# A change to a kernel

A Trainium2 kernel in raw Bass. Each change is traced through the code before it is run; then its result is given, and at the end why.

## The inputs

From the reference program:

~~~python
D_MODEL = 1024
BATCH = 1
SEQ = 512
DEPTH = 2
N_MIXERS = 2
N_POOL_GROUPS = 4
POOL_GROUP = D_MODEL // N_POOL_GROUPS
POOL_WINDOWS = (2, 4, 8, 16)
N_HEADS = 16
QK_NOPE = 64
QK_ROPE = 32
V_HEAD = 64
Q_LORA = D_MODEL // 4
KV_LORA = D_MODEL // 8
ROPE_THETA = 10000.0
D_FF = 11 * D_MODEL // 4
Q_BLOCK = 128
EPS = 1e-6
N_MOD = 9
N_POOL_LAYERS = (DEPTH + 1) // 2
N_MLA_LAYERS = DEPTH // 2
ATTN_SCALE = (QK_NOPE + QK_ROPE) ** -0.5
HEAD_DIM = 64
SB_HEADS = 8
SB_WIDTH = SB_HEADS * HEAD_DIM
NSA_HEADS = 8
NSA_KV_HEADS = 2
NSA_GROUP = NSA_HEADS // NSA_KV_HEADS
NSA_WIDTH = NSA_HEADS * HEAD_DIM
NSA_KV_WIDTH = NSA_KV_HEADS * HEAD_DIM
NSA_BRANCHES = 3
CMP_LEN = 32
CMP_STRIDE = 16
CMP_HIDDEN = 256
SEL_BLOCK = 64
SEL_TOP_N = 8
WINDOW = 512
NORM_EPS = 1e-6
FORCED_BONUS = 1e4
NEG_INF = -1e30
N_IN = 4 * SB_WIDTH + NSA_WIDTH + 6 * NSA_KV_WIDTH + NSA_BRANCHES * NSA_HEADS + NSA_WIDTH + 2 * D_MODEL
_drawn_inputs = setup_inputs
def setup_inputs(seed=0):
    out = dict(first_inputs(seed))
    for name, value in second_inputs(seed + 1).items():
        if name != "x":
            out[name + "_2"] = value
    return out
def setup_inputs(seed=0):
    import zlib
    import numpy as np
    out = dict(_drawn_inputs(seed))
    spreads = {}
    factors = {'pool_b': 3.956,
     'mla_q_norm': 6.183,
     'norm_g_2': 8.0,
     'q_norm_g_2': 8.0,
     'k_norm_g_2': 8.0,
     'cmp_pe_2': 8.0,
     'cmp_b1_2': 8.0}
    for name, (base, spread) in spreads.items():
        noise = np.random.default_rng([zlib.crc32(name.encode()), seed]).standard_normal(out[name].shape)
        drawn = base * np.exp(spread * noise) if base else spread * noise
        out[name] = __import__('jax').numpy.asarray(drawn.astype(out[name].dtype))
    for name, factor in factors.items():
        out[name] = (out[name] * factor).astype(out[name].dtype)
    return out
~~~

## The kernel

This version passes the check below. Parts that the changes do not touch are left out, as marked.

~~~python
from contextlib import ExitStack
import numpy as np
import concourse.bass as bass
from concourse import mybir
ALU = mybir.AluOpType
ACT = mybir.ActivationFunctionType
AXX = mybir.AxisListType.X
F32 = mybir.dt.float32
F32R = mybir.dt.float32r
I32 = mybir.dt.int32
P = 128
D = 1024
S = 512
NC = D // P
FF = 2816
NF = FF // P
UNIT = NC * P
RAW, RING, LEAD = 2, 4, 2
HEADS = 16
EPS = 1e-6
ATTN_SCALE = 96 ** -0.5
# ... lines 22 to 28 left out
        self.sem, self.values, self.planned, self.given = sem, {}, 0, 0
    def plan(self, *labels):
        for label in labels:
            assert label not in self.values, label
            self.planned += 1
            self.values[label] = self.planned
    def plan_loop(self, label, total):
        self.values[label] = self.planned
        self.planned += total
    def at(self, label):
        return self.values[label]
    def give(self, instruction, label):
        self.given += 1
        assert self.values[label] == self.given, (label, self.values[label], self.given)
        instruction.then_inc(self.sem, 1)
# ... lines 44 to 48 left out
        self.engine, self.sem, self.n = engine, sem, 0
    def link(self, instruction):
        instruction.then_inc(self.sem, 1)
        self.n += 1
    def sync(self):
        self.engine.wait_ge(self.sem, self.n)
# ... lines 55 to 59 left out
        self.at, self.n = {}, 0
    def add(self, name, n):
        self.at[name] = self.n
# ... lines 63 to 73 left out
def kernel_program(nc, stream, ada, xT, params, consts, constsr, pool_band, mla_rope, rope_cst,
                   pos, w2, out, NU):
    col = param_columns()
    with ExitStack() as ctx:
        top = [(nc.sbuf_base + 63) // 64 * 64]
        def at(name, shape, dt=F32):
            size = 4 * int(np.prod(shape[1:]))
            made = nc.alloc_sbuf_tensor_at(name, shape, dt, offset=top[0])
            top[0] += (size + 31) // 32 * 32
            return made
# ... lines 84 to 87 left out
        sq_base = top[0]
# ... lines 89 to 92 left out
        ta = at("ta", [P, 2, S])
        tb = at("tb", [P, 2, S])
# ... lines 95 to 107 left out
        region = top[0]
        top[0] = h_base
        y_ffn = at("y_ffn", [P, NC, S])
        top[0] = h_base
        pt2_hi = at("pt2_hi", [P, 2, 4, S], F32R)
        pt2_lo = at("pt2_lo", [P, 2, 4, S], F32R)
        top[0] = region
# ... lines 115 to 119 left out
        top[0] = region
# ... lines 121 to 126 left out
        psum = ctx.enter_context(nc.psum_tensor("psum", [P, 8, S], F32))
        def sem(name):
            return ctx.enter_context(nc.semaphore(name))
# ... lines 130 to 134 left out
        stage_loaded = sem("stage_loaded")
        hi_ready, lo_ready = sem("hi_ready"), sem("lo_ready")
# ... lines 137 to 140 left out
        prod = Signal(sem("products"))
        evac = Signal(sem("evacuated"))
        evac_hi = Signal(sem("evacuated_hi"))
        sq_ready = Signal(sem("squares"))
        sums = Signal(sem("sums"))
# ... lines 146 to 149 left out
        scaled = Signal(sem("scaled"))
        part_hi = Signal(sem("part_hi"))
        h_ready = Signal(sem("h_ready"))
        value = Signal(sem("values"))
        ysum.plan("start")
        own = {}
        def bank(g):
            return psum[:, g % 4]
        class Cursor:
            u, g, last_norm = 0, 4, None
        cur = Cursor()
        evac.plan(*[("g", g) for g in range(4)])
        def plan_unit(*groups):
            prod.plan(("u", cur.u))
            for g in groups:
                prod.values[("g", g)] = prod.planned
            cur.u += 1
# ... lines 167 to 183 left out
        def plan_pre(L, split=True):
# ... lines 185 to 238 left out
        def split_hi(act, u):
            if u >= NU:
                return
            act.wait_ge(raw_loaded[u % RAW], 16 * (u // RAW + 1))
            if u >= RING:
                act.wait_ge(prod.sem, prod.at(("u", u - RING)))
            act.activation(w_hi[:, u % RING], raw[:, u % RAW], ACT.Copy).then_inc(hi_ready, 1)
        def split_lo(dve, u):
            if u >= own["by_gpsimd"]:
                return
            dve.wait_ge(hi_ready, u + 1)
            dve.tensor_tensor(w_lo[:, u % RING], raw[:, u % RAW], w_hi[:, u % RING].bitcast(F32),
                              ALU.subtract).then_inc(lo_ready, 1)
# ... lines 252 to 274 left out
        def three_passes(pe, dst, weights, moving, first=True, last=True, skip=False):
            n, total = 0, 3 * len(weights)
            for wi, mi in ((0, 0), (1, 0), (0, 1)):
                for w, m in zip(weights, moving):
                    mm = pe.matmul(dst, w[wi], m[mi], start=(first and n == 0),
                                   stop=(last and n == total - 1), skip_group_check=skip)
                    n += 1
            return mm
        def unit_blocks(u, blocks, width=P):
            s = u % RING
            return [(w_hi[:, s, b * width:(b + 1) * width], w_lo[:, s, b * width:(b + 1) * width])
                    for b in blocks]
        def chunks_of(hi, lo, ks):
            return [(hi[:, k], lo[:, k]) for k in ks]
        def free_bank(pe, g):
            pe.wait_ge(evac.sem, evac.at(("g", g - 4)))
# ... lines 291 to 313 left out
        def norm_act(act, L, sources, n_of, width=S):
# ... lines 315 to 323 left out
        def root_act(act, L, n_of, width=S):
            if own[L, "before"] is not None:
                act.wait_ge(rstd_ready.sem, rstd_ready.at(own[L, "before"]))
            std_ready.give(act.activation(std[:, :width], psum[:, 7, :width], ACT.Sqrt,
                                          scale=1.0 / n_of, bias=eps[:, 0:1]), L)
        def norm_pe(pe, L, n, matrix, width=S):
            if own[L, "before"] is not None:
                pe.wait_ge(std_ready.sem, std_ready.at(own[L, "before"]))
# ... lines 332 to 336 left out
        def norm_dve(dve, L, width=S):
# ... lines 338 to 342 left out
            pe.wait_ge(std_ready.sem, std_ready.at(own[L, "before"]))
            sums.give(pe.matmul(psum[:, 7], ones[:], std[:], start=True, stop=True), L)
        def pre_act(act, L, before, shift=None, split=True, norm=True):
# ... lines 346 to 357 left out
        def pre_dve(dve, own_order, L, gains, scale=None, shift=None, split=True, norm=True):
# ... lines 359 to 537 left out
        def ffn_dve(dve, own_order, L, gains, mods, segments, j2):
# ... lines 539 to 542 left out
            def pair(i, q, j, rows):
# ... lines 544 to 558 left out
                dve.tensor_tensor(a_lo[:, f, :].rearrange("p a n -> p (a n)"), tb[:, s],
                                  a_hi[:, f, :].bitcast(F32).rearrange("p a n -> p (a n)"),
                                  ALU.subtract).then_inc(evac.sem, 1)
# ... lines 562 to 592 left out
        def pool_pe(pe, L):
            norm_pe(pe, (L, "pre"), NC, ones[:])
            u, g = own[L, "u"], own[L, "g"]
            for group in range(4):
                pair, half = divmod(group, 2)
                s = (u + pair) % RING
                pe.wait_ge(lo_ready, u + pair + 1)
                pe.wait_ge(h_ready.sem, h_ready.at((L, 2 * group + 1)))
                ws = [tuple(w[:, s, 512 * half + 256 * k:512 * half + 256 * k + 256] for w in (w_hi, w_lo))
                      for k in range(2)]
                for t in range(4):
                    tok = slice(t * P, (t + 1) * P)
                    if half == 0:
                        free_bank(pe, g + 4 * pair + t)
                    mm = three_passes(pe, bank(g + 4 * pair + t)[:, 256 * half:256 * half + 256],
                                      [(h_hi[:, 2 * group + k, tok], h_lo[:, 2 * group + k, tok]) for k in range(2)],
                                      ws, first=(half == 0), last=(half == 1), skip=True)
# ... lines 610 to 612 left out
            pe.wait_ge(h_ready.sem, h_ready.at((L, "band")))
            for c in range(NC):
# ... lines 615 to 617 left out
                for t in range(4):
                    q0, q1 = max(0, t * P - EDGE), min(S, (t + 1) * P + EDGE)
                    kind = (0, 1, 1, 2)[t]
# ... lines 621 to 654 left out
        def pool_dve(dve, own_order, L, gains):
            pre_dve(dve, own_order, L, gains(0), scale=4, shift=3)
            dve.wait_ge(part_hi.sem, part_hi.at((L, "band")))
# ... lines 658 to 687 left out
        def softmax_pe(pe, L, A, extra):
            last = 4 * A["tasks"]
# ... lines 690 to 722 left out
        def values_pe(pe, L, A, t, passes):
            g, first, final, dst = A["group"](t)
# ... lines 725 to 728 left out
            rows = A["rows"](t)
# ... lines 730 to 739 left out
        def softmax_act(act, L, A, extra):
            last = 4 * A["tasks"]
            def hi(k):
                t, i = divmod(k, 4)
                act.wait_ge(turned.sem, turned.at((L, k)))
                if i == 0 and t >= A["slots"]:
                    act.wait_ge(prod.sem, prod.at(("pv", L, t - A["slots"])))
                rows = A["rows"](t)
# ... lines 748 to 767 left out
        def softmax_dve(dve, order, L, A, extra):
            last = 4 * A["tasks"]
            def maximum(k):
# ... lines 771 to 773 left out
                dve.wait_ge(scores.sem, scores.at((L, k)))
# ... lines 775 to 778 left out
            def scale(k):
# ... lines 780 to 788 left out
            def lo(k):
                t, i = divmod(k, 4)
                dve.wait_ge(turned_hi.sem, turned_hi.at((L, k)))
                rows = A["rows"](t)
# ... lines 793 to 807 left out
        scores = Signal(sem("scores"))
# ... lines 809 to 814 left out
        def evac_split_act(act, g, hi, factor=1.0):
            act.wait_ge(prod.sem, prod.at(("g", g)))
            evac_hi.give(act.activation(hi, bank(g), ACT.Copy, scale=factor), g)
        def evac_split_dve(dve, g, hi, lo, factor=1.0):
            dve.wait_ge(evac_hi.sem, evac_hi.at(g))
# ... lines 820 to 846 stand in the diff
            u, g = cur.u, cur.g
            own[L, "u"], own[L, "g"] = u, g
            plan_pre(L)
            own[L, "loaded"] = 16 * (stage_loads[0] + 3)
            stage_loads[0] += 3
            for k in range(4):
                plan_unit(cur.g)
# ... lines 854 to 857 left out
            for c in range(2):
                scaled.plan((L, "cq", c))
                part_hi.plan((L, "cq", c))
                h_ready.plan((L, "cq", c))
# ... lines 862 to 870 stand in the diff
            for c in range(4):
                if c == 3:
                    plan_unit(cur.g)
                else:
# ... lines 875 to 921 stand in the diff
            plan_ynorm((L, "post"))
            for n in range(NC):
                plan_unit(cur.g)
                evac.plan(("g", cur.g))
# ... lines 926 to 1012 stand in the diff
            dense_first(pe, L, u, g)
            for k in range(2, 4):
                dense(pe, u + k, g + k)
# ... lines 1016 to 1053 stand in the diff
            act.wait_ge(scaled.sem, scaled.at(label))
            part_hi.give(act.activation(hi, src, ACT.Copy, scale=factor), label)
        def split_value_dve(dve, label, src, hi, lo):
            dve.wait_ge(part_hi.sem, part_hi.at(label))
            h_ready.give(dve.tensor_tensor(lo, src, hi.bitcast(F32), ALU.subtract), label)
        def mla_act(act, order, L, before):
            u, g = own[L, "u"], own[L, "g"]
            act.wait_ge(x_ready.sem, x_ready.at((before, 0)))
            act.dma_start(mrope[:], mla_rope).then_inc(stage_loaded, 16)
            act.dma_start(mconst[:, 0], consts[:, IDENT * P:(IDENT + 1) * P]).then_inc(stage_loaded, 16)
            act.dma_start(mconst[:, 1], consts[:, PERM32 * P:(PERM32 + 1) * P]).then_inc(stage_loaded, 16)
            pre_act(act, L, before, 12)
            for k in range(4):
                split_hi(act, u + k + LEAD)
            norm_act(act, (L, "nq"), [(lat[:, c], (evac.sem, evac.at(("g", g + c)))) for c in range(2)], 256)
            norm_act(act, (L, "nkv"), [(lat[:, 2], (evac.sem, evac.at(("g", g + 2))))], P)
# ... lines 1070 to 1090 stand in the diff
            split_hi(act, u + 1)
            out_act(act, L, u, g, y_ffn)
        def out_act(act, L, u, g, y):
            q0, y0 = sq_ready.at((L, "post")), ysum.at((L, "post"))
            preload(act, ACT.Sqrt)
            for n in range(NC):
                split_hi(act, u + n + LEAD)
# ... lines 1098 to 1103 left out
        def rotate_dve(dve, order, label, src, cos, sin, swapped, dst):
            order.step(dve.tensor_tensor(dst, src, cos, ALU.mult))
            dve.wait_ge(sums.sem, sums.at(label))
            order.step(dve.tensor_tensor(std[:, :dst.shape[1]], swapped, sin, ALU.mult))
            scaled.give(dve.tensor_tensor(dst, dst, std[:, :dst.shape[1]], ALU.add), label)
        def mla_dve(dve, order, L, gains):
            u, g = own[L, "u"], own[L, "g"]
            pre_dve(dve, order, L, gains(0), scale=13, shift=12)
            for k in range(4):
                split_lo(dve, u + k + LEAD)
# ... lines 1114 to 1119 stand in the diff
                scaled.give(dve.scalar_tensor_tensor(out=ta[:, c], in0=lat[:, c], scalar=par[:, qn + c:qn + c + 1],
                                                     in1=rstd[:], op0=ALU.mult, op1=ALU.mult), (L, "cq", c))
            for c in range(2):
                split_value_dve(dve, (L, "cq", c), ta[:, c], cq_hi[:, c], cq_lo[:, c])
            dve.wait_ge(h_ready.sem, h_ready.at((L, "cq", 1)))
            norm_dve(dve, (L, "nkv"))
# ... lines 1126 to 1157 stand in the diff
            split_lo(dve, u + 1)
            out_dve(dve, L, u, g, y_ffn)
            post_dve(dve, order, L, y_ffn, gains(1), 14, 1.0)
        def out_dve(dve, L, u, g, y):
            q0, y0 = sq_ready.at((L, "post")), ysum.at((L, "post"))
            ysum.give(dve.memset(std[:], 0.0), ((L, "post"), "zero"))
            for n in range(NC):
                split_lo(dve, u + n + LEAD)
# ... lines 1166 to 1170 left out
        top[0] = region
# ... lines 1172 to 1189 left out
        top[0] = hybrid
        cload = at("cload", [P, NCONSTR, P])
        top[0] = hybrid
# ... lines 1193 to 1217 left out
        top[0] = pt_base
# ... lines 1219 to 1223 left out
        top[0] = rope_base
        pt1.append([at("pt1b_hi", [P, 13, P], F32R), at("pt1b_lo", [P, 13, P], F32R)])
        assert top[0] <= kc_base
        top[0] = mod_base
# ... lines 1228 to 1230 left out
        top[0] = pt_base
# ... lines 1232 to 1234 left out
        top[0] = after_q
# ... lines 1236 to 1246 left out
        MERGE = []
# ... lines 1248 to 1253 left out
        for kind, _, _ in MERGE:
# ... lines 1255 to 1267 left out
        def plan_hybrid(l):
            L = ("hy", l)
            def group():
                cur.g += 1
                return cur.g - 1
# ... lines 1273 to 1372 left out
            for k in range(96):
                for f in merge_ends(k):
                    kind, i, unit = MERGE[f]
# ... lines 1376 to 1400 left out
        def natural_pe(pe, u, g, per_unit, width, units_of):
            for t in range(4):
                free_bank(pe, g + t)
            for m in range(units_of):
                pe.wait_ge(lo_ready, u + m + 1)
                s = (u + m) % RING
                ks = range(per_unit * m, min(per_unit * (m + 1), NC))
                for t in range(4):
                    tok = slice(t * P, (t + 1) * P)
                    mm = three_passes(
# ... lines 1411 to 1413 left out
                        first=(m == 0), last=(m == units_of - 1))
# ... lines 1415 to 1708 left out
                pe.wait_ge(scaled.sem, scaled.at((L, "rot", n - 2)))
# ... lines 1710 to 1726 left out
                dve.wait_ge(sums.sem, sums.at((L, "rot", n - 2)))
                dve.wait_ge(scaled.sem, scaled.at((L, "rot", n - 2)))
# ... lines 1729 to 1735 left out
                dve.wait_ge(h_ready.sem, h_ready.at((L, "rot", n - 2)))
            dst = tb[:, n % 2, 0:w]
            order.step(dve.tensor_tensor(dst, ta[:, n % 2, 0:w], rcos[:, off:off + w], ALU.mult))
            dve.wait_ge(sums.sem, sums.at((L, "rot", n)))
            order.step(dve.tensor_tensor(pn[:, 0, 0:w], psum[:, 4 + n % 2, 0:w], rsin[:, off:off + w],
                                         ALU.mult))
            scaled.give(dve.tensor_tensor(dst, dst, pn[:, 0, 0:w], ALU.add), (L, "rot", n))
# ... lines 1743 to 1804 left out
            pe.wait_ge(h_ready.sem, h_ready.at((L, "rot", 6)))
# ... lines 1806 to 1954 left out
        def hybrid_dve(dve, order, l):
# ... lines 1956 to 1962 left out
            for c in range(8):
                split_lo(dve, u + c + LEAD)
                hi, lo = ((ya_hi, ya_lo) if c < 4 else (ka_hi, ka_lo))
# ... lines 1966 to 1968 left out
            for t in range(4):
                dve.wait_ge(evac_hi.sem, evac_hi.at(g + 8 + t))
# ... lines 1971 to 1989 left out
            for s in range(14):
# ... lines 1991 to 1996 left out
                elif s < 10:
                    kv, side = divmod(s - 6, 2)
# ... lines 1999 to 2008 left out
            for t in range(4):
                dve.wait_ge(evac_hi.sem, evac_hi.at(g + 14 + t))
# ... lines 2011 to 2022 left out
            for kv in range(2):
                pe_col = col.at["cmp_pe"] + 32 * l + 16 * kv
                dve.wait_ge(h_ready.sem, h_ready.at((L, "rot", 6 if kv else 5)))
                if kv == 0:
                    dve.wait_ge(sums.sem, sums.at((L, "rot", 5)))
                else:
                    dve.wait_ge(prod.sem, prod.at(("g", g - 1)))
                for side in range(2):
                    for a in range(2):
                        blocks_of = zk[:, kv, side].rearrange("p (j b) -> p b j", b=8)[:, :, a:a + 31]
                        dst = flat(ta, 992).rearrange("p (q s j) -> p q s j", q=16, s=2)[:, 8 * a:8 * a + 8, side]
# ... lines 2034 to 2055 left out
                else:
                    dve.wait_ge(evac_hi.sem, evac_hi.at(g))
# ... lines 2058 to 2061 left out
            dve.wait_ge(scaled.sem, scaled.at((L, "gates")))
            softmax_dve(dve, order, L, attention, nsa_extra(L))
            g = own[L, "gc"]
            def merge_lo(n):
                dve.wait_ge(part_hi.sem, part_hi.at((L, "mg", n)))
# ... lines 2067 to 2069 left out
            for n in range(NC):
                dve.wait_ge(prod.sem, prod.at(("g", g + n)))
                if n >= 2:
                    dve.wait_ge(h_ready.sem, h_ready.at((L, "mg", n - 2)))
# ... lines 2074 to 2095 left out
        last = ("hy", 1)
# ... lines 2097 to 2105 left out
        def _(sp):
            sp.dma_start(par[:], params).then_inc(small_loaded, 16)
            sp.dma_start(ones[:], consts[:, ONES * P:(ONES + 1) * P]).then_inc(small_loaded, 16)
            rows = [ada[4 * k:4 * k + 4].rearrange("t p n -> p t n") for k in range(4)]
            sp.dma_start(ada_first[:, 0:4], rows[0]).then_inc(first_loaded[0], 16)
            sp.dma_start(ada_first[:, 12:16], rows[3]).then_inc(first_loaded[3], 16)
            for u in range(RAW):
                sp.dma_start(raw[:, u], stream[u]).then_inc(raw_loaded[u], 16)
            with sp.Fori(0, (NU - RAW) // RAW) as i:
                for k in range(RAW):
                    sp.wait_ge(lo_ready, i * RAW + (k + 1))
                    sp.dma_start(raw[:, k], stream[bass.ds(i * RAW + (k + RAW), 1)]
                                 .rearrange("a p n -> p (a n)")).then_inc(raw_loaded[k], 16)
            if NU % RAW:
                sp.wait_ge(lo_ready, NU - RAW)
                sp.dma_start(raw[:, (NU - 1) % RAW], stream[NU - 1]).then_inc(raw_loaded[(NU - 1) % RAW], 16)
            for c in range(NC):
                sp.wait_ge(*stream_ready(last, c))
# ... lines 2124 to 2126 left out
        def _(pool):
# ... lines 2128 to 2130 left out
            first = 2 * NC
            for k in range(2):
                pool.dma_start(ada_raw[:, k], ada[first + k]).then_inc(ada_loaded[k], 16)
            pieces = 18 * NC
            with pool.Fori(0, (pieces - first - 2) // 2) as i:
                for k in range(2):
                    pool.wait_ge(ada_used, i * 2 + (first + k + 1))
# ... lines 2138 to 2141 left out
        def _(pe):
# ... lines 2143 to 2152 left out
        def _(act):
# ... lines 2154 to 2171 left out
        def _(dve):
# ... lines 2173 to 2189 left out
            mla_dve(dve, order, "mla", gains(1, 1))
            ffn_dve(dve, order, "ffn3", gains(1, 2), 15, with_ada["ffn3"], down_ada["ffn3"])
            hybrid_dve(dve, order, 0)
            hybrid_dve(dve, order, 1)
def mla_units(units, blocks, w_in, w_uq, w_uk, w_uv, w_o):
    f = np.float32
# ... lines 2196 to 2210 stand in the diff
             "n_gate", "n_z", "gate_a", "gate_b")
    widths = (512, 512, 512, 512, 512, 128, 128, 128, 128, 128, 128, 24, 512, D, D)
    w, start = {}, 0
    for name, n in zip(names, widths):
# ... lines 2215 to 2241 left out
def constants():
# ... lines 2243 to 2262 left out
    for g, w in enumerate((2, 4, 8, 16)):
        first, end = np.maximum(pos - w // 2, 0), np.minimum(pos + w // 2, S)
# ... lines 2265 to 2280 left out
def kernel(x, c, ada_w, ada_b, norm_g, ffn_w_in, ffn_w_out, pool_w, pool_b, pool_scale, mla_w_in,
# ... lines 2282 to 2289 left out
    def blocks(w):
        k, n = w.shape
        return w.reshape(k // P, P, n // P, P).transpose(2, 0, 1, 3)
    def units(b):
        b = b.reshape(-1, P, P)
        n = -(-len(b) // 8)
        if len(b) % 8:
            b = np.concatenate([b, np.zeros((8 * n - len(b), P, P), f)])
        return b.reshape(n, 8, P, P).transpose(0, 2, 1, 3).reshape(n, P, UNIT)
    def ffn_units(layer, sub):
        w_in, w_out = a_(ffn_w_in)[layer, sub], a_(ffn_w_out)[layer, sub]
        gate, up = blocks(w_in[:, :FF]), blocks(w_in[:, FF:])
        first = units(np.stack([gate, up], 1))
# ... lines 2303 to 2332 left out
    for name, v in inputs.items():
        arrays[name + "_in"] = np.ascontiguousarray(v)
        aps[name] = nc.dram_tensor(name + "_in", v.shape, mybir.dt.from_np(v.dtype),
                                   kind="ExternalInput").ap()
# ... lines 2337 to 2340 left out
~~~

## The check

Each version is built for the chip and then run in the instruction-level simulator with its race detector on. The run must end, and the outputs must be finite and agree with the reference within bounds. A version can fail by a data race, a semaphore race, a deadlock, NaN or inf, wrong values, a read of memory that it has not written, or a refusal by the build. The simulator fills memory that was never written with NaN and refuses most reads of bytes that still belong to an earlier tile. The race detector takes semaphore waits and drains, with what follows from them, as order. Queue order serves between TensorE's matmuls and transposes, except in the row-tile case below; on another engine it does not order a compute instruction's write after an earlier compute instruction's read, whatever the distance. It also counts as data races, when nothing orders them, two engines on one PSUM bank and 32-partition quadrant, reads included; two matmuls from different row tiles of one tiling mode into one bank and quadrant; and two Pool instructions in which different Q7 cores both read or both write the same 16 partitions, the cores being counted from each operand's start partition. A wait on an engine's compute instruction covers its earlier compute instructions. Most reads of SBUF or PSUM bytes last written under another tensor's name are refused, padding included.

## Change 1, to the kernel above

~~~diff
--- before.py
+++ after.py
@@ -820,27 +820,30 @@
             evac.give(dve.scalar_tensor_tensor(out=lo, in0=bank(g), scalar=factor, in1=hi.bitcast(F32),
                                                op0=ALU.mult, op1=ALU.subtract), ("g", g))
         top[0] = region
-        lat = at("lat", [P, 4, S])
-        top[0] = region
-        ql_hi = at("ql_hi", [P, 2, S], F32R)
-        ql_lo = at("ql_lo", [P, 2, S], F32R)
+        qt_hi = at("qt_hi", [P, 4, S], F32R)
+        qt_lo = at("qt_lo", [P, 4, S], F32R)
+        kt_hi = at("kt_hi", [P, 4, S], F32R)
+        kt_lo = at("kt_lo", [P, 4, S], F32R)
         cq_hi = at("cq_hi", [P, 2, S], F32R)
         cq_lo = at("cq_lo", [P, 2, S], F32R)
+        vt_hi = at("vt_hi", [P, 2, 4, 3, 64], F32R)
+        vt_lo = at("vt_lo", [P, 2, 4, 3, 64], F32R)
+        qr_hi = at("qr_hi", [P, 4, S], F32R)
+        qr_lo = at("qr_lo", [P, 4, S], F32R)
+        mconst = at("mconst", [P, 2, P])
+        on_base = top[0]
+        on_hi = at("on_hi", [P, 8, S], F32R)
+        on_lo = at("on_lo", [P, 8, S], F32R)
+        mla_end = top[0]
+        top[0] = on_base
+        lat = at("lat", [P, 4, S])
+        mrope = at("mrope", [P, 2, S])
+        turned_q = at("turned_q", [P, 2, S])
+        top[0] = sq_base
         kv_hi = at("kv_hi", [P, S], F32R)
         kv_lo = at("kv_lo", [P, S], F32R)
-        kr_hi = at("kr_hi", [P, S], F32R)
-        kr_lo = at("kr_lo", [P, S], F32R)
-        v_hi = at("v_hi", [P, 4, P], F32R)
-        v_lo = at("v_lo", [P, 4, P], F32R)
-        qn_hi = at("qn_hi", [P, 8, S], F32R)
-        qn_lo = at("qn_lo", [P, 8, S], F32R)
-        qr_hi = at("qr_hi", [P, 4, S], F32R)
-        qr_lo = at("qr_lo", [P, 4, S], F32R)
-        pm = at("pm", [P, 2, S])
-        ol_hi = at("ol_hi", [P, 2, S], F32R)
-        ol_lo = at("ol_lo", [P, 2, S], F32R)
-        mrope = at("mrope", [P, 2, S])
-        mconst = at("mconst", [P, 2, P])
+        top[0] = mla_end
+        rope_moved = [sem("rope_moved%d" % i) for i in range(2)]
         assert top[0] <= nc.sbuf_usable_end, (top[0], nc.sbuf_usable_end)
         stage_loads = [1]
         def plan_mla(L):
@@ -862,9 +865,7 @@
             scaled.plan((L, "kv"))
             part_hi.plan((L, "kv"))
             h_ready.plan((L, "kv"))
-            sums.plan((L, "turned_kv"), (L, "rot", "k"))
-            part_hi.plan((L, "v"))
-            h_ready.plan((L, "v"))
+            sums.plan((L, "rot", "k"))
             scaled.plan((L, "rot", "k"))
             part_hi.plan((L, "rot", "k"))
             h_ready.plan((L, "rot", "k"))
@@ -875,47 +876,46 @@
                     prod.plan(("g", cur.g))
                 evac.plan(("g", cur.g))
                 cur.g += 1
-            for c in range(8):
-                if c % 4 == 3:
-                    plan_unit(cur.g)
-                else:
-                    prod.plan(("g", cur.g))
-                evac_hi.plan(cur.g)
-                evac.plan(("g", cur.g))
+            for c in range(4):
+                for signal in (sums, scaled, part_hi, h_ready):
+                    signal.plan((L, "rot", c))
+            events = own[L, "events"] = {}
+            own[L, "uq"], own[L, "uk"], own[L, "uv"] = cur.u, cur.u + 1, cur.u + 2
+            def unit_of(kind, p):
+                return {"q": own[L, "uq"] + 3 * (p // 4), "k": own[L, "uk"], "v": own[L, "uv"]}[kind]
+            def group(kind, p):
+                label = events[kind, p] = cur.g
                 cur.g += 1
-            for c in range(4):
-                sums.plan((L, "rot", c))
-                scaled.plan((L, "rot", c))
-                part_hi.plan((L, "rot", c))
-                h_ready.plan((L, "rot", c))
-            events = own[L, "events"] = {}
-            uk, uv = cur.u, cur.u + 1
-            def group(kind, n, unit_end=None):
-                label = cur.g
-                if unit_end is not None:
-                    prod.plan(("u", unit_end))
-                    prod.values[("g", label)] = prod.planned
+                if kind == "pv":
+                    return
+                if p == 7 or (kind == "q" and p == 3):
+                    prod.plan(("u", unit_of(kind, p)))
+                    prod.values["g", label] = prod.planned
                 else:
                     prod.plan(("g", label))
-                if kind == "pv":
-                    prod.values[("pv", L, n)] = prod.planned
                 evac_hi.plan(label)
                 evac.plan(("g", label))
-                events[kind, n] = label
-                cur.g += 1
-            group("ql", 0)
+            own[L, "unit_of"] = unit_of
+            for kind in "qkv":
+                group(kind, 0)
             for k in range(4 * HEADS):
                 t, i = divmod(k, 4)
-                if i == 0 and t + 1 < HEADS:
-                    group("ql", t + 1, uk + 2 * ((t + 1) // 8) if (t + 1) % 8 == 7 else None)
+                p = t // 2
+                if i == 2 and t >= 2 and t % 2 == 0:
+                    evac_hi.plan(events["pv", p - 1])
+                    evac.plan(("g", events["pv", p - 1]))
+                kind = {(0, 0): "q", (0, 2): "k", (1, 0): "v"}.get((t % 2, i))
+                if kind and p + 1 < 8:
+                    group(kind, p + 1)
+                if (t % 2, i) == (1, 0):
+                    group("pv", p)
                 if i == 1 and t >= 1:
-                    group("pv", t - 1)
-                if i == 3 and t >= 1 and (t - 1) % 2 == 1:
-                    p = (t - 1) // 2
-                    group("uv", p, uv + 2 * (p // 4) if p % 4 == 3 else None)
-            group("pv", HEADS - 1)
-            group("uv", HEADS // 2 - 1, uv + 2)
-            own[L, "uk"], own[L, "uv"] = uk, uv
+                    prod.plan(("pv", L, t - 1))
+            prod.plan(("pv", L, HEADS - 1))
+            evac_hi.plan(events["pv", 7])
+            evac.plan(("g", events["pv", 7]))
+            for p in range(8):
+                prod.values["g", events["pv", p]] = prod.at(("pv", L, 2 * p + 1))
             cur.u += 4
             plan_softmax(L, {"tasks": HEADS})
             own[L, "wo"], own[L, "wog"] = cur.u, cur.g
@@ -926,87 +926,118 @@
                 cur.g += 1
             plan_post(L)
         def mla_scores(pe, t, i, dst):
-            q = slice(i * P, (i + 1) * P)
-            r, row = t // 4, 32 * (t % 4)
+            q, ev = slice(i * P, (i + 1) * P), own["mla", "events"]
             if i == 0:
-                pe.wait_ge(evac.sem, evac.at(("g", own["mla", "events"]["ql", t])))
-            three_passes(pe, dst, [(ql_hi[:, t % 2, q], ql_lo[:, t % 2, q])], [(kv_hi[:], kv_lo[:])],
-                         last=False, skip=True)
-            rows = slice(row, row + 32)
-            return three_passes(pe, dst, [(qr_hi[rows, r, q], qr_lo[rows, r, q])],
-                                [(kr_hi[rows, :], kr_lo[rows, :])], first=False, skip=True)
+                pe.wait_ge(evac.sem, max(evac.at(("g", ev["q", t // 2])), evac.at(("g", ev["k", t // 2]))))
+                pe.wait_ge(rope_moved[t // 2 % 2], 64 * (t // 4 + 1))
+            return three_passes(pe, dst, [(qt_hi[:, t % 4, q], qt_lo[:, t % 4, q])],
+                                [(kt_hi[:, t % 4], kt_lo[:, t % 4])], skip=True)
+        def mla_free(pe, g, t):
+            free_bank(pe, g)
+            pe.wait_ge(evac.sem, evac.at(("g", own["mla", "events"]["v", t // 2])))
         mla_attention = {
             "tasks": HEADS, "width": lambda t, i: S, "scores": mla_scores,
-            "gate": lambda t, i: None, "p": pm, "slots": 2,
+            "gate": lambda t, i: None, "p": ta, "slots": 2,
             "place": lambda m, t, rows, n, i: (pt2_hi, pt2_lo)[m][0:rows, t % 2, 0:n, i * P:(i + 1) * P],
             "moving": lambda m, t, rows, j: (pt2_hi, pt2_lo)[m][0:rows, t % 2, j, :],
             "rows": lambda t: P, "blocks": lambda t: 4, "start": lambda t, j: 0,
-            "values": lambda t, j: (v_hi[:, j], v_lo[:, j]), "ident": mconst[:, 0],
+            "values": lambda t, j: tuple(v[:, t // 2 % 2, j, t % 2:t % 2 + 2, :].rearrange("p a n -> p (a n)")
+                                         for v in (vt_hi, vt_lo)),
+            "ident": mconst[:, 0],
             "parts": {1: (0, 1, 2)},
-            "group": lambda t: (own["mla", "events"]["pv", t], True, True, bank(own["mla", "events"]["pv", t])),
-            "free": lambda pe, g, t: free_bank(pe, g),
+            "group": lambda t: (own["mla", "events"]["pv", t // 2], t % 2 == 0, t % 2 == 1,
+                                bank(own["mla", "events"]["pv", t // 2])),
+            "free": mla_free,
             "bank7": ("mla", "nkv"),
         }
+        ROPE_ROWS = {0: (64, 64), 1: (32, 32), 2: (96, 64), 3: (0, 32)}
         def mla_extra(L):
+            def product(pe, kind, p):
+                g, u = own[L, "events"][kind, p], own[L, "unit_of"](kind, p)
+                free_bank(pe, g)
+                pe.wait_ge(lo_ready, u + 1)
+                if kind == "q":
+                    mm = three_passes(pe, bank(g), unit_blocks(u, [2 * (p % 4), 2 * (p % 4) + 1]),
+                                      chunks_of(cq_hi, cq_lo, (0, 1)))
+                elif kind == "k":
+                    mm = three_passes(pe, bank(g), unit_blocks(u, [p]), [(kv_hi[:], kv_lo[:])])
+                else:
+                    for j in range(4):
+                        tok = slice(j * P, (j + 1) * P)
+                        mm = three_passes(pe, bank(g)[:, tok], [(kv_hi[:, tok], kv_lo[:, tok])],
+                                          unit_blocks(u, [p]), first=(j == 0), last=(j == 3), skip=True)
+                prod.give(mm, ("u", u) if p == 7 or (kind == "q" and p == 3) else ("g", g))
+            def heads(kind, p):
+                hi, lo = (qt_hi, qt_lo) if kind == "q" else (kt_hi, kt_lo)
+                return [(slice(64 * side, 64 * side + 64), (2 * p + side) % 4, hi, lo) for side in range(2)]
+            def values_view(g):
+                return bank(g).rearrange("p (a b n) -> p a b n", a=4, b=2)
+            def high(act, kind, p):
+                g = own[L, "events"][kind, p]
+                if kind in "qk" and p >= 2:
+                    act.wait_ge(scores.sem, scores.at((L, 4 * (2 * p - 3) + 3)))
+                if kind == "q":
+                    for t in (2 * p, 2 * p + 1):
+                        src, to = ROPE_ROWS[t % 4]
+                        for a, b in ((qt_hi, qr_hi), (qt_lo, qr_lo)):
+                            act.dma_start(a[to:to + 32, t % 4].bitcast(F32), b[src:src + 32, t // 4].bitcast(F32)).then_inc(rope_moved[p % 2], 16)
+                if kind == "v":
+                    if p >= 2:
+                        act.wait_ge(prod.sem, prod.at(("g", own[L, "events"]["pv", p - 2])))
+                    act.wait_ge(prod.sem, prod.at(("g", g)))
+                    evac_hi.give(act.activation(vt_hi[:, p % 2, :, 0:3:2, :], values_view(g), ACT.Copy), g)
+                elif kind == "pv":
+                    evac_split_act(act, g, on_hi[:, p])
+                else:
+                    act.wait_ge(prod.sem, prod.at(("g", g)))
+                    for side, (rows, slot, hi, _) in enumerate(heads(kind, p)):
+                        op = act.activation(hi[rows, slot], bank(g)[rows], ACT.Copy,
+                                            scale=ATTN_SCALE if kind == "q" else 1.0)
+                    evac_hi.give(op, g)
+            def low(dve, kind, p):
+                g = own[L, "events"][kind, p]
+                if kind == "pv":
+                    evac_split_dve(dve, g, on_hi[:, p], on_lo[:, p])
+                    return
+                dve.wait_ge(evac_hi.sem, evac_hi.at(g))
+                if kind == "v":
+                    op = dve.tensor_tensor(vt_lo[:, p % 2, :, 0:3:2, :], values_view(g),
+                                           vt_hi[:, p % 2, :, 0:3:2, :].bitcast(F32), ALU.subtract)
+                else:
+                    for rows, slot, hi, lo in heads(kind, p):
+                        op = dve.scalar_tensor_tensor(out=lo[rows, slot], in0=bank(g)[rows],
+                                                      scalar=ATTN_SCALE if kind == "q" else 1.0,
+                                                      in1=hi[rows, slot].bitcast(F32), op0=ALU.mult,
+                                                      op1=ALU.subtract)
+                evac.give(op, ("g", g))
             def run(eng, who, k, phase=0):
-                ev, uk, uv = own[L, "events"], own[L, "uk"], own[L, "uv"]
                 todo = []
                 if k == -1:
-                    todo.append(("ql", 0))
+                    todo = [(kind, 0) for kind in "qkv"]
                 elif k == 4 * HEADS:
                     if who != "pe":
-                        todo.append(("pv", HEADS - 1))
-                    todo.append(("uv", HEADS // 2 - 1))
+                        todo = [("pv", 7)]
                 else:
                     t, i = divmod(k, 4)
+                    p, at_ = t // 2, (t % 2, i)
                     if who == "pe":
-                        if phase == 0 and i == 0 and t + 1 < HEADS:
-                            todo.append(("ql", t + 1))
-                        if phase == 1 and i == 3 and t >= 2 and t % 2 == 0:
-                            todo.append(("uv", t // 2 - 1))
+                        kind = {(0, 0): "q", (0, 2): "k", (1, 0): "v"}.get(at_)
                     else:
-                        if phase == 1 and i == 0 and t >= 3 and t % 2 == 1:
-                            todo.append(("uv", (t - 3) // 2))
-                        if phase == 0 and i == 1 and t + 1 < HEADS:
-                            todo.append(("ql", t + 1))
-                        if phase == 1 and i == 2 and t >= 1:
-                            todo.append(("pv", t - 1))
-                for kind, n in todo:
-                    g = ev[kind, n]
+                        kind = {(0, 1): "q", (0, 3): "k", (1, 1): "v"}.get(at_)
+                        if phase == 1 and at_ == (0, 2) and p >= 1:
+                            todo.append(("pv", p - 1))
+                    if kind and phase == 0 and p + 1 < 8:
+                        todo.append((kind, p + 1))
+                for kind, p in todo:
                     if who == "pe":
-                        free_bank(eng, g)
-                        if kind == "ql":
-                            u = uk + 2 * (n // 8)
-                            eng.wait_ge(lo_ready, u + 1)
-                            mm = three_passes(eng, bank(g), unit_blocks(u, [n % 8]),
-                                              chunks_of(qn_hi, qn_lo, [n // 2]))
-                            prod.give(mm, ("g", g) if n % 8 != 7 else ("u", u))
-                        else:
-                            u = uv + 2 * (n // 4)
-                            eng.wait_ge(lo_ready, u + 1)
-                            eng.wait_ge(evac.sem, evac.at(("g", ev["pv", 2 * n + 1])))
-                            mm = three_passes(eng, bank(g), unit_blocks(u, [2 * (n % 4), 2 * (n % 4) + 1]),
-                                              chunks_of(ol_hi, ol_lo, [0, 1]))
-                            prod.give(mm, ("g", g) if n % 4 != 3 else ("u", u))
-                        continue
-                    if kind == "ql":
-                        dst = (ql_hi[:, n % 2], ql_lo[:, n % 2])
-                        if n >= 2 and who == "act":
-                            eng.wait_ge(scores.sem, scores.at((L, 4 * (n - 2) + 3)))
-                    elif kind == "pv":
-                        dst = (ol_hi[:, n % 2], ol_lo[:, n % 2])
-                        if n >= 2 and who == "act":
-                            eng.wait_ge(prod.sem, prod.at(("g", ev["uv", n // 2 - 1])))
+                        product(eng, kind, p)
+                    elif who == "act":
+                        high(eng, kind, p)
                     else:
-                        dst = (qn_hi[:, n], qn_lo[:, n])
-                    factor = ATTN_SCALE if kind == "ql" else 1.0
-                    if who == "act":
-                        evac_split_act(eng, g, dst[0], factor)
-                    else:
-                        evac_split_dve(eng, g, *dst, factor)
+                        low(eng, kind, p)
             return run
         def rotary(r):
-            return ta[:, r] if r < 2 else pm[:, r - 2]
+            return ta[:, r] if r < 2 else turned_q[:, r - 2]
         def mla_pe(pe, L):
             u, g = own[L, "u"], own[L, "g"]
             norm_pe(pe, (L, "pre"), NC, ones[:])
@@ -1016,38 +1047,29 @@
             norm_pe(pe, (L, "nq"), 2, ones[:])
             norm_pe(pe, (L, "nkv"), 1, ones[:])
             pe.wait_ge(stage_loaded, own[L, "loaded"])
-            pe.wait_ge(scaled.sem, scaled.at((L, "kv")))
-            for j in range(4):
-                mm = pe.transpose(psum[:, 6, j * P:(j + 1) * P], tb[:, 0, j * P:(j + 1) * P], mconst[:, 0])
-            sums.give(mm, (L, "turned_kv"))
             sums.give(pe.matmul(psum[:, 5], mconst[:, 1], lat[:, 3], start=True, stop=True), (L, "rot", "k"))
             u, g = u + 4, g + 4
             pe.wait_ge(h_ready.sem, h_ready.at((L, "cq", 1)))
-            for c in range(12):
-                if c % 4 == 0:
-                    pe.wait_ge(lo_ready, u + c // 4 + 1)
+            pe.wait_ge(lo_ready, u + 1)
+            for c in range(4):
                 free_bank(pe, g + c)
-                mm = three_passes(pe, bank(g + c), unit_blocks(u + c // 4, (2 * (c % 4), 2 * (c % 4) + 1)),
+                mm = three_passes(pe, bank(g + c), unit_blocks(u, (2 * c, 2 * c + 1)),
                                   chunks_of(cq_hi, cq_lo, (0, 1)))
-                prod.give(mm, ("u", u + c // 4) if c % 4 == 3 else ("g", g + c))
-                if c >= 5 and c % 2 == 1:
-                    r = (c - 5) // 2
-                    pe.wait_ge(evac.sem, evac.at(("g", g + r)))
-                    if r:
-                        pe.wait_ge(scaled.sem, scaled.at((L, "rot", r - 1)))
-                    else:
-                        pe.wait_ge(scaled.sem, scaled.at((L, "rot", "k")))
-                    sums.give(pe.matmul(psum[:, 5], mconst[:, 1], rotary(r), start=True, stop=True),
-                              (L, "rot", r))
+                prod.give(mm, ("u", u) if c == 3 else ("g", g + c))
+            for r in range(4):
+                pe.wait_ge(evac.sem, evac.at(("g", g + r)))
+                pe.wait_ge(scaled.sem, scaled.at((L, "rot", r - 1 if r else "k")))
+                sums.give(pe.matmul(psum[:, 5], mconst[:, 1], rotary(r), start=True, stop=True),
+                          (L, "rot", r))
             pe.wait_ge(h_ready.sem, h_ready.at((L, "rot", 3)))
             softmax_pe(pe, L, mla_attention, mla_extra(L))
             u, g = own[L, "wo"], own[L, "wog"]
-            pe.wait_ge(evac.sem, evac.at(("g", own[L, "events"]["uv", 7])))
+            pe.wait_ge(evac.sem, evac.at(("g", own[L, "events"]["pv", 7])))
             for n in range(NC):
                 pe.wait_ge(lo_ready, u + n + 1)
                 free_bank(pe, g + n)
                 mm = three_passes(pe, bank(g + n), unit_blocks(u + n, range(NC)),
-                                  chunks_of(qn_hi, qn_lo, range(NC)))
+                                  chunks_of(on_hi, on_lo, range(NC)))
                 prod.give(mm, ("u", u + n))
             ynorm_pe(pe, (L, "post"))
         def split_value_act(act, label, src, hi, factor=1.0):
@@ -1070,21 +1092,15 @@
             for c in range(2):
                 split_value_act(act, (L, "cq", c), ta[:, c], cq_hi[:, c])
             split_value_act(act, (L, "kv"), tb[:, 0], kv_hi[:])
-            act.wait_ge(sums.sem, sums.at((L, "turned_kv")))
-            part_hi.give(act.activation(v_hi[:], psum[:, 6].rearrange("p (a n) -> p a n", n=P), ACT.Copy), (L, "v"))
-            split_value_act(act, (L, "rot", "k"), tb[:, 1], kr_hi[:])
+            act.wait_ge(scaled.sem, scaled.at((L, "rot", "k")))
+            for rows, first in ((slice(64, 96), 0), (slice(32, 64), 1)):
+                op = act.activation(kt_hi[rows, first:4:2], tb[rows, 1:2].broadcast_to((32, 2, S)), ACT.Copy)
+            part_hi.give(op, (L, "rot", "k"))
             u, g = u + 4, g + 4
-            split_hi(act, u + 2)
-            split_hi(act, u + 3)
-            for c in range(8):
-                if c == 4:
-                    split_hi(act, u + 4)
-                evac_split_act(act, g + 4 + c, qn_hi[:, c])
-                if c % 2 == 1:
-                    r = c // 2
-                    split_value_act(act, (L, "rot", r), tb[:, r % 2], qr_hi[:, r])
-            split_hi(act, u + 5)
-            split_hi(act, u + 6)
+            for k in range(2, 5):
+                split_hi(act, u + k)
+            for r in range(4):
+                split_value_act(act, (L, "rot", r), tb[:, r % 2], qr_hi[:, r])
             softmax_act(act, L, mla_attention, mla_extra(L))
             u, g = own[L, "wo"], own[L, "wog"]
             split_hi(act, u)
@@ -1114,6 +1130,12 @@
             for k in range(4):
                 dve.wait_ge(prod.sem, prod.at(("g", g + k)))
                 evac.give(dve.tensor_copy(lat[:, k], bank(g + k)), ("g", g + k))
+            for tile in (qt_hi, qt_lo, kt_hi, kt_lo):
+                order.link(dve.memset(tile[96:128, 0:4:2].bitcast(F32), 0.0))
+                order.link(dve.memset(tile[0:32, 1:4:2].bitcast(F32), 0.0))
+            for tile in (vt_hi, vt_lo):
+                order.link(dve.memset(tile[:, :, :, 1, :].bitcast(F32), 0.0))
+            order.sync()
             qn, kn = col.at["q_norm"], col.at["kv_norm"]
             norm_dve(dve, (L, "nq"))
             for c in range(2):
@@ -1126,32 +1148,23 @@
             scaled.give(dve.scalar_tensor_tensor(out=tb[:, 0], in0=lat[:, 2], scalar=par[:, kn:kn + 1],
                                                  in1=rstd[:], op0=ALU.mult, op1=ALU.mult), (L, "kv"))
             split_value_dve(dve, (L, "kv"), tb[:, 0], kv_hi[:], kv_lo[:])
-            dve.wait_ge(part_hi.sem, part_hi.at((L, "v")))
-            h_ready.give(dve.tensor_tensor(v_lo[:], psum[:, 6].rearrange("p (a n) -> p a n", n=P),
-                                           v_hi[:].bitcast(F32), ALU.subtract), (L, "v"))
             dve.wait_ge(stage_loaded, own[L, "loaded"])
             rotate_dve(dve, order, (L, "rot", "k"), lat[:, 3], mrope[:, 0], mrope[:, 1], psum[:, 5], tb[:, 1])
-            split_value_dve(dve, (L, "rot", "k"), tb[:, 1], kr_hi[:], kr_lo[:])
+            dve.wait_ge(part_hi.sem, part_hi.at((L, "rot", "k")))
+            for rows, first in ((slice(64, 96), 0), (slice(32, 64), 1)):
+                op = dve.tensor_tensor(kt_lo[rows, first:4:2], tb[rows, 1:2].broadcast_to((32, 2, S)),
+                                       kt_hi[rows, first:4:2].bitcast(F32), ALU.subtract)
+            h_ready.give(op, (L, "rot", "k"))
             u, g = u + 4, g + 4
             for r in range(4):
                 dve.wait_ge(prod.sem, prod.at(("g", g + r)))
                 evac.give(dve.tensor_scalar(rotary(r), bank(g + r), ATTN_SCALE, None, ALU.mult), ("g", g + r))
-            split_lo(dve, u + 2)
-            split_lo(dve, u + 3)
-            for c in range(8):
-                if c == 4:
-                    split_lo(dve, u + 4)
-                evac_split_dve(dve, g + 4 + c, qn_hi[:, c], qn_lo[:, c])
-                if c % 2 == 0:
-                    continue
-                r = c // 2
+            for r in range(4):
                 dve.wait_ge(evac.sem, evac.at(("g", g + r)))
                 dve.wait_ge(h_ready.sem, h_ready.at((L, "rot", r - 2 if r >= 2 else "k")))
                 rotate_dve(dve, order, (L, "rot", r), rotary(r), mrope[:, 0], mrope[:, 1], psum[:, 5],
                            tb[:, r % 2])
                 split_value_dve(dve, (L, "rot", r), tb[:, r % 2], qr_hi[:, r], qr_lo[:, r])
-            split_lo(dve, u + 5)
-            split_lo(dve, u + 6)
             softmax_dve(dve, order, L, mla_attention, mla_extra(L))
             u, g = own[L, "wo"], own[L, "wog"]
             split_lo(dve, u)
@@ -2196,15 +2209,13 @@
     rotary = np.tile(w_in[:, 384:416], (1, 4))
     latents = blocks(np.concatenate([w_in[:, :384], rotary], 1))
     nope = w_uq[:, :, :64].reshape(256, 1024)
-    rope = w_uq[:, :, 64:].reshape(256, 512)
-    lift = np.zeros((HEADS, P, P), f)
-    project = np.zeros((HEADS, P, P), f)
-    for h in range(HEADS):
-        half = slice(64 * (h % 2), 64 * (h % 2) + 64)
-        lift[h, half] = w_uk[:, h].T
-        project[h, :, half] = w_uv[:, h]
-    return [units(latents), units(blocks(rope)), units(blocks(nope)), units(lift[:8]),
-            units(project[:8]), units(lift[8:]), units(project[8:]), units(blocks(w_o))]
+    turning = [4 * r + h for r in range(4) for h in (3, 1, 0, 2)]
+    rope = w_uq[:, turning, 64:].reshape(256, 512)
+    queries = units(blocks(nope))
+    keys = units(w_uk.reshape(P, 8, P).transpose(1, 0, 2))
+    values = w_uv.reshape(1, P, UNIT)
+    return [units(latents), units(blocks(rope)), queries[:1], keys, values, queries[1:],
+            units(blocks(w_o))]
 def hybrid_units(units, blocks, w_in, cmp_w1, w_up_a, w_up_b, w_out):
     f = np.float32
     names = ("sb_q", "sb_k", "sb_v", "sb_z", "n_q", "n_kc", "n_vc", "n_ks", "n_vs", "n_kw", "n_vw",
~~~

### Trace

1. The diff in order.
 - Allocation: qt/kt (four head slots each), vt (two pair slots, three 64-column thirds) and on_hi/on_lo are new. lat, mrope and turned_q sit under on_hi, kv_hi/kv_lo move to `sq_base`, and two `rope_moved` semaphores appear.
 - plan_mla: turned_kv and v signals go. Rope queries take one unit, then q/k/v/pv events over units uq..uq+3.
 - mla_scores, values, groups: K=128 products on packed heads. p becomes `ta`.
 - mla_extra: q, k, v products, their evacuations and rope DMAs.
 - mla_pe: rope unit, four rotations, output from on_hi/on_lo.
 - mla_act: kt rope copies, then `split_hi` for u+2..u+4, then four qr splits.
 - mla_dve: memsets and kt_lo are added; `split_lo` for u+2..u+6 is removed.
 - Host: head order `turning`, new unit order.

2. Does the packing agree? `turning` puts heads 3,1,0,2 on rows 0,32,64,96. ROPE_ROWS has sources 64,32,96,0 for t%4 = 0,1,2,3, which matches. Even slots hold nope on 0:64, rope on 64:96 and zero on 96:128. Odd slots hold zero on 0:32, rope on 32:64 and nope on 64:128. kt has the same layout. Every row of K=128 is written.

3. Do rope DMAs read finished data? For p=0 ACT has already waited for scaled (rot,3). That DVE instruction follows the (rot,0) to (rot,2) lo writes, and those waited for part_hi. Thus qr r=0 is covered. Row r=3 is first used at p=6, after a scores wait; PE waited for h_ready (rot,3) before any score. Each pair issues 2x2 DMAs = 64 counts. Head 0 waits 64 on semaphore 0, head 4 waits 128 there, head 15 waits 64*4=256 on semaphore 1. Pair p+2 is issued only after scores of head 2p+1, so no other increment meets the wait. This closes with `scores.at((L, 4 * (2 * p - 3) + 3))`.

4. Do evacuation plans match execution? With G the first label: q0,k0,v0 = G..G+2, q1=G+3, k1=G+4, v1=G+5, pv0=G+6, q2=G+7, k2=G+8, v2=G+9, pv1=G+10. ACT/DVE evacuate q at (0,1), pv(p-1) at (0,2), k at (0,3), v at (1,1). The plan appends q, then pv before k, then v: the same order. pv1 needs evac of pv0, reached at t=2, i=2, before pv1's values at t=3, i=1. At the end pv7 needs q7's bank, long evacuated. No bank cycle. The label given inside `values_pe` is in left-out lines.

5. Values: stationary thirds 0:2 give [v_even, 0], thirds 1:3 give [0, v_odd]. The middle third is memset. Even starts and odd finishes the group, so rows 0:64 and 64:128 receive their own heads. In the v product only j=0 starts. The Trainium skill's PSUM page says that clears the bank's bits, and later disjoint columns overwrite. Correct.

6. Reuse: lat 8 KiB, mrope 4 KiB and turned_q 4 KiB equal on_hi's 16 KiB. Their last reads precede h_ready (rot,3), which precedes every pv product. ta's readers end there too. kv at `sq_base` depends on left-out sizes. The region grows from 93 to 101 KiB; the total cannot be formed.

7. Unit supply. Let R be the rope unit, so uq=R+1, k=R+2, v=R+3 and the second q unit=R+4. The retained `for k in range(4): split_lo(dve, u + k + LEAD)` has old u=R-4, so it reaches units R-2..R+1. lo_ready then stands at R+2 in counts (units 0..R+1).

8. Who increments for R+2, R+3 and R+4? ACT still calls `split_hi(act, u + k)` for k=2,3,4. DVE's lines `split_lo(dve, u + 2)` to `split_lo(dve, u + 6)` are removed, and neither `low` nor `run` contains a split. The next printed call is `split_lo(dve, u)` after softmax_dve. There u is wo = R+5.

9. Could GpSimd be doing it? `split_lo` returns for `u >= own["by_gpsimd"]`, whose value is left out. The printed Pool program first runs a loop of (144-16-2)/2 = 63 trips, each with waits on `ada_used`, the last for 62*2+16+2 = 142 of 144 pieces. ffn_dve is called for ffn3, after mla, with `with_ada["ffn3"], down_ada["ffn3"]`. If those hold pieces, Pool is not past its loop during mla, and the threshold lies at the hybrid layers. The kept calls in MLA and hybrid code do not decide it. The printed lines favour DVE owning these units, without proving it.

10. Under DVE ownership, follow ACT. Unit R+3's raw slot was unit R+1's; SP needs lo_ready >= R+2, which holds. Unit R+4's slot was R+2's; SP waits for lo_ready >= R+3, which never comes. `split_hi` of R+4 waits on raw_loaded forever. ACT therefore never reaches `split_value_act(act, (L, "rot", r), ...)`. DVE's `split_value_dve` for rot 0 waits on part_hi. PE waits for scaled (rot,1), ahead of its wait for h_ready (rot,3).

11. Is there a rescue? PE would also stop at k0's `pe.wait_ge(lo_ready, u + 1)` with u=R+2, needing R+3. DVE's only later increment sits behind softmax_dve, which needs those products. The cycle is independent of schedule.

12. Ranking: the missing lo splits for three units come first and are certain if DVE owns them. No race or layout fault was found before that. The remaining doubt is `by_gpsimd`, and second the hidden space total. The forecast is a deadlock in the MLA layer, SP, ACT, DVE and PE all waiting on lo_ready's consequences.

Verdict before the run: it deadlocks (chance of passing: 32 in 100).

### Result

The version failed with a data race.

~~~text
RaceCondition: Single-core race (core 0)
READ(lat_96) without proper synchronization with prior op WRITE(lat_96) which is DVE instruction #751, but this READ is only synchronized with DVE instructions through #750.
Prior Instruction I-18251 : DVE TensorCopy wait:S[products]>=224 out=[dt.float32@lat_96_set+1536:[[2048, 128], [1, 512]]] in=[dt.float32@psum_set+1536:[[4096, 128], [1, 512]]]  update:S[evacuated]++1
Current Instruction I-3063 :  PE Matmult wait:S[stage_loaded]>=64 out=[dt.float32@psum_set+2560:[[4096, 128], [1, 512]]] in=[dt.float32@lat_96_set+1536:[[2048, 128], [1, 512]], dt.float32@mconst_93_set+128:[[256, 128], [1, 128]]] start_tensor_calc=True stop_tensor_calc=True tile_size=(128, 128) tile_position=(0, 0)  update:S[sums]++1
~~~

## Trying a fix

DVE #751 is the fourth latent copy, products >= 224, into `lat[:, 3]` (offset 1536). The PE matmul into `psum[:, 5]` reads it after waiting only for `stage_loaded` >= 64. Its other order reaches #750, the copy of `lat[:, 2]`, likely through the "nkv" squares. Change 1 removed the transposes together with `pe.wait_ge(scaled.sem, scaled.at((L, "kv")))`; that DVE product follows all four copies, so the wait also covered `lat[:, 3]`. It must return before the matmul; the evacuation of g+3 would serve too, but this wait is the proven one. The same slip, a deleted line with a second duty, stands in `mla_dve`: steps 8 to 11 trace the lost low splits of three units. The guarded `split_lo` calls return, doing nothing where GpSimd owns the unit.

~~~diff
--- before.py
+++ after.py
@@ -1048,4 +1048,5 @@
             norm_pe(pe, (L, "nkv"), 1, ones[:])
             pe.wait_ge(stage_loaded, own[L, "loaded"])
+            pe.wait_ge(scaled.sem, scaled.at((L, "kv")))
             sums.give(pe.matmul(psum[:, 5], mconst[:, 1], lat[:, 3], start=True, stop=True), (L, "rot", "k"))
             u, g = u + 4, g + 4
@@ -1160,4 +1161,6 @@
                 dve.wait_ge(prod.sem, prod.at(("g", g + r)))
                 evac.give(dve.tensor_scalar(rotary(r), bank(g + r), ATTN_SCALE, None, ALU.mult), ("g", g + r))
+            for k in range(2, 5):
+                split_lo(dve, u + k)
             for r in range(4):
                 dve.wait_ge(evac.sem, evac.at(("g", g + r)))
~~~

The `scaled` wait orders the matmul after #751, and DVE gives it without needing that matmul. The three low splits follow the rope evacuations, so PE can finish unit R, which ACT needs for R+4, and SP gets the counts for both raw slots. No planned count changes and no space is added. The remaining risk is a race hidden so far in the new packed tiles, the rope DMAs or the reused `sq_base` bytes; the orders recounted for these hold. Chance of passing: 66 in 100.

The patched version passed the check.

The run confirms the patched version, which was not run on a chip. The restored wait cures the fault but over-orders: PE also waits for DVE's "kv" product, as it did before change 1, where g+3's evacuation suffices for this read. "The same slip" and "the lost low splits" guessed at left-out `by_gpsimd`; no run tested that hunk alone. The "so" in the forecast's "so PE can finish unit R" does not hold: the banks of the rope groups need only the latent evacuations, so PE can finish unit R wherever the splits stand relative to the rope evacuations.

## Why change 1 failed

The deciding rule is the check's: between a write on one engine and a later read on another, semaphore waits and drains, with what follows from them, count as order. A wait on an instruction does not by itself reach later instructions of that engine. Before the change, DVE gave `(L, "kv")` after all four copies. The waits kept before the read end one copy short, and `stage_loaded` counts DMAs only.

The architecture page of the Trainium skill calls unsynchronised access to the same memory by parallel engines a real hazard. A chip could therefore rotate stale keys. Whether its timing would expose this was not run.

The trace in hindsight. No step visited the first read of `lat[:, 3]` by PE. Step 1 noted that turned_kv went, but the wait removed with it was never followed. Step 6 asked only whether `lat` was finished before `on_hi` reused it, not whether it was written before it was read.

Steps 8 to 11 built a deadlock on DVE owning the lo splits. Step 9 admitted that this was unproven, yet step 12 forecast it. No run bears that deadlock out: the failing run reported a race, and the patched version has both hunks, so its pass does not show that the `split_lo` calls were needed. Where `if u >= own["by_gpsimd"]` returns, they do nothing. Step 12's statement that no race had been found rested on an incomplete walk of the waits.

To carry over. When a change deletes a computation together with its wait, list every later access that the wait also covered, on that engine or on one ordered after it. For each, find the remaining order that reaches the earlier access it depends on, since a wait for the copy into `lat[:, 2]` does not cover the later copy into `lat[:, 3]`.
